# A change to a kernel

A Trainium2 kernel in Tile for eight cores. Each change is traced through the code before it is run; then its result is given, and at the end why.

## The inputs

From the reference program:

~~~python
D_MODEL = 1024
BATCH = 1
SEQ = 512
DEPTH = 1
MIX_WIDTH = D_MODEL
POOL_WIDTH = MIX_WIDTH // 2
SGU_WIDTH = MIX_WIDTH - POOL_WIDTH
POOL_WINDOWS = (2, 4, 8, 16)
N_POOL_GROUPS = len(POOL_WINDOWS)
POOL_GROUP_DIM = POOL_WIDTH // N_POOL_GROUPS
SGU_HEADS = 4
SGU_HEAD_DIM = SGU_WIDTH // SGU_HEADS
SGU_CHUNK = 128
IN_WIDTH = POOL_WIDTH + 2 * SGU_WIDTH
PEER_HEADS = 8
PEER_N_KEYS = 128
PEER_N_EXPERTS = PEER_N_KEYS * PEER_N_KEYS
PEER_D_QUERY = 256
PEER_D_HALF = PEER_D_QUERY // 2
PEER_TOPK = 16
PEER_TOKEN_BLOCK = 128
NORM_EPS = 1e-6
kernel_name = "hybrid_pool_sgu_peer_block"
_drawn_inputs = setup_float32
def setup_float32(seed: int = 0) -> dict:
    key = jax.random.key(0)
    ks = jax.random.split(key, 20)
    f32 = jnp.float32
    L = DEPTH
    def nrm(k, shape, scale):
        return jax.random.normal(k, shape, f32) * scale
    def gain(k, shape):
        return 1.0 + 0.02 * jax.random.normal(k, shape, f32)
    return {
        "x": jax.random.normal(ks[0], (BATCH, SEQ, D_MODEL), f32),
        "norm_mix": gain(ks[1], (L, D_MODEL)),
        "w_in": nrm(ks[2], (L, D_MODEL, IN_WIDTH), D_MODEL ** -0.5),
        "pool_w": nrm(ks[3], (L, N_POOL_GROUPS, POOL_GROUP_DIM, POOL_GROUP_DIM), POOL_GROUP_DIM ** -0.5),
        "pool_scale": gain(ks[4], (L, N_POOL_GROUPS, POOL_GROUP_DIM)),
        "sgu_ln_g": gain(ks[5], (L, SGU_HEADS, SGU_HEAD_DIM)),
        "sgu_ln_b": nrm(ks[6], (L, SGU_HEADS, SGU_HEAD_DIM), 0.02),
        "sgu_w": nrm(ks[7], (L, SGU_HEADS, SGU_CHUNK, SGU_CHUNK), SGU_CHUNK ** -0.5),
        "sgu_b": gain(ks[8], (L, SGU_HEADS, SGU_CHUNK)),
        "out_norm_pool": gain(ks[9], (L, POOL_WIDTH)),
        "out_norm_sgu": gain(ks[10], (L, SGU_WIDTH)),
        "w_out": nrm(ks[11], (L, MIX_WIDTH, D_MODEL), MIX_WIDTH ** -0.5),
        "norm_ffn": gain(ks[12], (L, D_MODEL)),
        "peer_wq": nrm(ks[13], (L, D_MODEL, PEER_HEADS * PEER_D_QUERY), D_MODEL ** -0.5),
        "peer_keys": nrm(ks[14], (L, 2, PEER_N_KEYS, PEER_D_HALF), PEER_D_HALF ** -0.5),
        "peer_u": nrm(ks[15], (L, PEER_N_EXPERTS, D_MODEL), D_MODEL ** -0.5),
        "peer_v": nrm(ks[16], (L, PEER_N_EXPERTS, D_MODEL), PEER_TOPK ** -0.5),
        "norm_final": gain(ks[17], (D_MODEL,)),
    }
def setup_float32(seed=0):
    import zlib
    import numpy as np
    out = dict(_drawn_inputs(seed))
    spreads = {}
    factors = {'norm_mix': 2.708,
     'pool_scale': 13.423,
     'sgu_ln_g': 32.23,
     'sgu_ln_b': 31.297,
     'sgu_b': 24.341,
     'out_norm_pool': 13.339,
     'out_norm_sgu': 12.338,
     'norm_ffn': 14.993,
     'norm_final': 8.3}
    for name, (base, spread) in spreads.items():
        noise = np.random.default_rng([zlib.crc32(name.encode()), seed]).standard_normal(out[name].shape)
        drawn = base * np.exp(spread * noise) if base else spread * noise
        out[name] = __import__('jax').numpy.asarray(drawn.astype(out[name].dtype))
    for name, factor in factors.items():
        out[name] = (out[name] * factor).astype(out[name].dtype)
    return out
def setup_inputs():
    return {k: jnp.asarray(v).astype(jnp.bfloat16) for k, v in setup_float32(0).items()}
~~~

## The kernel

This version passes the check below.

~~~python
import contextlib
import numpy as np
import ml_dtypes
import concourse.bass as bass
from concourse import mybir
from concourse.replica_groups import get_hbm_peer
F = mybir.ActivationFunctionType
A = mybir.AluOpType
BF = mybir.dt.bfloat16
F32 = mybir.dt.float32
I32 = mybir.dt.int32
GROUPS = [list(range(8))]
EPS = 1e-6
CH = ("core_a", "core_b", "hbm")
WINS = (2, 4, 8, 16)
def input_shard_spec():
    pair = {nm: (None, "hbm", None) for nm in ("sgu_ln_g", "sgu_ln_b", "pool_scale", "sgu_b")}
    return {
        "peer_u": (None, CH, None),
        "peer_v": (None, CH, None),
        "peer_wq": (None, None, CH),
        "sgu_w": (None, "hbm", None, None),
        "pool_w": (None, "hbm", None, None),
        "out_norm_pool": (None, "hbm"),
        "out_norm_sgu": (None, "hbm"),
        **pair,
    }
def _tables():
    tab = np.zeros((8, 128, 768), np.float32)
    for c in range(8):
        start = c // 2 * 128
        tok = [(c % 2 * 64 + i) % 128 for i in range(128)]
        at = {t: i for i, t in enumerate(tok)}
        for i, t in enumerate(tok):
            for g in range(2):
                w = WINS[c % 2 * 2 + g]
                cnt = min(start + t + 1, w)
                for back in range(cnt):
                    if t >= back:
                        tab[c, at[t - back], g * 128 + i] += 1.0 / cnt
                    else:
                        tab[c, 16 + t - back, 512 + g * 128 + i] += 1.0 / cnt
                tab[c, i, g * 128 + i] -= 1.0
            for k, q in enumerate(tok):
                tab[c, k, 256 + i] = q <= t
            tab[c, t, 384 + i] = 1.0
    return tab.reshape(8 * 128, 768).astype(ml_dtypes.bfloat16)
def _statics():
    st = np.zeros((128, 323), np.float32)
    st[:, 0:128] = np.eye(128)
    for p in range(128):
        if p < 64:
            st[p, 128 + p // 4 * 4:128 + p // 4 * 4 + 4] = 1.0 / 1024
        st[p, 192 + 3 + 4 * (p % 16)] = 1.0
        st[p, 259 + p % 64] = 1.0
    return st.astype(ml_dtypes.bfloat16)
class InOrder:
    def __init__(self, engine, keep):
        self.engine, self.keep = engine, keep
    def __getattr__(self, name):
        call = getattr(self.engine, name)
        def run(*args, **kwargs):
            inst = call(*args, **kwargs)
            self.keep(inst)
            return inst
        return run
def kernel(tc, ins, outs):
    nc = tc.nc
    out = outs[0]
    x = ins["x"][0]
    tab_d = nc.inline_tensor(_tables(), name="tab")
    st_d = nc.inline_tensor(_statics(), name="stat")
    x1_d = nc.dram_tensor("x1_d", [64, 1024], F32)
    def behind(a, b):
        tc.add_manual_dep(a.ins, b.ins.name, mybir.DependencyInfo(mybir.DependencyClass.NoSync, mybir.DependencyReason.SCHED_ONLY), reason="queue order")
    last = {}
    def seq(queue, first, end=None):
        if queue in last:
            behind(first, last[queue])
        last[queue] = end or first
    pe = InOrder(nc.tensor, lambda inst: seq("PE", inst))
    dve = InOrder(nc.vector, lambda inst: seq("DVE", inst))
    act_e = InOrder(nc.scalar, lambda inst: seq("ACT", inst))
    def after(dma, inst):
        tc.add_manual_dep(dma.ins, inst.ins.name, mybir.DependencyInfo(mybir.DependencyClass.Sync, mybir.DependencyReason.DATA), reason="load order")
    with contextlib.ExitStack() as es:
        cp = es.enter_context(tc.sbuf_pool(name="cp", bufs=1))
        wk = es.enter_context(tc.sbuf_pool(name="wk", bufs=2))
        big = es.enter_context(tc.sbuf_pool(name="big", bufs=8))
        pp = es.enter_context(tc.psum_pool(name="pp", bufs=2))
        stat = cp.tile([128, 323], BF, name="stat")
        nc.scalar.dma_start(out=stat[:], in_=st_d[:, :])
        ident = stat[:, 0:128]
        vec0 = cp.tile([8, 128], BF, name="vec0")
        nc.sync.dma_start(out=vec0[:], in_=ins["norm_mix"][0].rearrange("(k p) -> k p", p=128))
        pid = nc.sync.partition_id()
        own0 = pid * 64
        xc = wk.tile([128, 1024], BF, name="xc", tag="t2")
        nc.sync.dma_start(out=xc[0:64, :], in_=x[bass.ds(own0, 64), :])
        wi = ins["w_in"][0].rearrange("(k p) n -> p k n", p=128)
        w_vp = big.tile([128, 2, 8, 256], BF, name="w_vp", tag="b8")
        w_v, w_p = w_vp[:, 0], w_vp[:, 1]
        w_u = big.tile([128, 8, 256], BF, name="w_u", tag="b8")
        apid = nc.scalar.partition_id()
        nc.scalar.dma_start(out=xc[64:128, :], in_=x[bass.ds(((apid // 2) * 2 + (apid + 1) % 2) * 64, 64), :])
        h256 = (pid % 2) * 256
        nc.sync.dma_start(out=w_v[:, 0:4, :], in_=wi[:, 0:4, bass.ds(h256 + 1024, 256)])
        xh = wk.tile([16, 1024], BF, name="xh", tag="t2")
        nc.scalar.dma_start(out=xh[:], in_=x[bass.ds(((apid // 2 + 3) % 4) * 128 + 112, 16), :])
        nc.scalar.dma_start(out=w_v[:, 4:8, :], in_=wi[:, 4:8, bass.ds((apid % 2) * 256 + 1024, 256)])
        nc.scalar.preload_act_table(F.Gelu)
        nc.sync.dma_start(out=w_p[:], in_=wi[:, :, bass.ds(h256, 256)])
        tab = cp.tile([128, 768], BF, name="tab")
        nc.sync.dma_start(out=tab[:], in_=tab_d[bass.ds(pid * 128, 128), :])
        ws = cp.tile([128, 2, 2, 64], BF, name="ws")
        wsv = ins["sgu_w"][0].rearrange("h t s -> t h s")
        for a in range(2):
            nc.sync.dma_start(out=ws[:, :, a, :], in_=wsv[:, :, bass.ds(((pid + a) % 2) * 64, 64)])
        nc.sync.dma_start(out=w_u[:], in_=wi[:, :, bass.ds(h256 + 512, 256)])
        wpool = cp.tile([128, 2, 128], BF, name="wpool")
        nc.sync.dma_start(out=wpool[:], in_=ins["pool_w"][0].rearrange("g c d -> c g d"))
        w_o = big.tile([128, 4, 1024], BF, name="w_o", tag="b8")
        wo = ins["w_out"][0].rearrange("(k p) n -> p k n", p=128)
        for i in range(2):
            nc.sync.dma_start(out=w_o[:, 2 * i:2 * i + 2, :], in_=wo[:, bass.ds((pid % 2) * 2 + 4 * i, 2), :])
        vecf = cp.tile([8, 128], BF, name="vecf")
        nc.sync.dma_start(out=vecf[:], in_=ins["norm_ffn"][0].rearrange("(k p) -> k p", p=128))
        xr2 = cp.tile([128, 512], BF, name="xr2")
        for n in range(2):
            nc.sync.dma_start(out=xr2[64 * n:64 * n + 64, :], in_=x[bass.ds(own0, 64), n * 512:(n + 1) * 512])
        wq = wk.tile([128, 8, 256], BF, name="wq", tag="t4", bufs=1)
        keys = cp.tile([128, 2, 128], BF, name="keys")
        nc.sync.dma_start(out=wq[:], in_=ins["peer_wq"][0].rearrange("(k p) n -> p k n", p=128))
        nc.sync.dma_start(out=keys[:], in_=ins["peer_keys"][0].rearrange("p k d -> k p d"))
        VO = {}
        vecs = cp.tile([12, 128], BF, name="vecs")
        o = 0
        for nm, n in (("sgu_ln_g", 2), ("sgu_ln_b", 2), ("pool_scale", 2), ("out_norm_pool", 2), ("out_norm_sgu", 2), ("sgu_b", 2)):
            VO[nm] = o
            src = ins[nm][0]
            if len(src.shape) == 1:
                src = src.rearrange("(k p) -> k p", p=128)
            nc.gpsimd.dma_start(out=vecs[o:o + n, :], in_=src)
            o += n
        NV = o
        uv = ins["peer_u"][0].rearrange("(a b) d -> b a d", b=128)
        vv = ins["peer_v"][0].rearrange("(a b) d -> b a d", b=128)
        uT = cp.tile([128, 16, 8, 128], BF, name="uT")
        u_nat = [big.tile([128, 4, 1024], BF, name=f"u_nat{i}", tag="b8") for i in range(4)]
        v_sb = []
        def load_u(i, lo=0, hi=4):
            return nc.sync.dma_start(out=u_nat[i][:, lo:hi], in_=uv[:, 4 * i + lo:4 * i + hi, :])
        def load_v(i):
            t = big.tile([128, 4, 1024], BF, name=f"v_sb{i}", tag="b8")
            v_sb.append(t)
            return nc.sync.dma_start(out=t[:], in_=vv[:, 4 * i:4 * i + 4, :])
        ones = cp.tile([128, 128], BF, name="ones")
        nc.vector.memset(ones[:], 1.0)
        onesf = cp.tile([128, 128], F32, name="onesf")
        nc.vector.memset(onesf[:], 0.5)
        twin = cp.tile([128, 2, 64], F32, name="twin")
        nc.gpsimd.tensor_scalar(twin[:], stat[:, 259:323].unsqueeze(1).to_broadcast([128, 2, 64]), 1.0 / 1024, None, op0=A.mult)
        eye = cp.tile([128, 128], F32, name="eye")
        nc.gpsimd.tensor_copy(eye[:], ident)
        mhalf = cp.tile([128, 8], F32, name="mhalf")
        nc.vector.memset(mhalf[:], -0.5)
        iota_k = cp.tile([128, 128], I32, name="iota_k")
        nc.gpsimd.iota(iota_k[:], [[1, 128]], channel_multiplier=0)
        def rstd(dst, ss, scale, rows, eng=nc.vector):
            tmp = wk.tile([128, 8], F32, name="rs_t")
            n = ss.shape[-1]
            eng.tensor_scalar(tmp[0:rows, 0:n], ss, scale, EPS, op0=A.mult, op1=A.add)
            return nc.gpsimd.tensor_tensor(dst, tmp[0:rows, 0:n], mhalf[0:rows, 0:n], op=A.pow)
        def gain(nm, n):
            return gains[:, VO[nm]:VO[nm] + n]
        def per_part(g, n):
            return g.unsqueeze(2).to_broadcast([128, g.shape[-1], n])
        def spin(n):
            idle = pp.tile([128, 512], F32, name="idle", tag="tp")
            for _ in range(n):
                pe.matmul(idle[:], lhsT=ones[:], rhs=ones[:].unsqueeze(1).to_broadcast([128, 4, 128]), start=True, stop=True)
        spin(8)
        pv0 = pp.tile([128, 8], BF, name="pv0", tag="tp")
        pe.transpose(pv0[:], vec0[:], ident[0:8, 0:8])
        g_mix = cp.tile([128, 8], F32, name="g_mix")
        dve.tensor_copy(g_mix[:], pv0[:])
        eps_t = cp.tile([128, 1], F32, name="eps_t")
        nc.gpsimd.memset(eps_t[:], EPS)
        ssx = cp.tile([128, 2], F32, name="ssx")
        ivx = cp.tile([128, 2], F32, name="ivx")
        sqx = wk.tile([128, 1024], BF, name="sqx", tag="sq")
        act_e.activation(sqx[:], xc[:], F.Square, accum_out=ssx[:, 0:1])
        sqh = wk.tile([16, 1024], BF, name="sqh", tag="sq")
        act_e.activation(sqh[:], xh[:], F.Square, accum_out=ssx[0:16, 1:2])
        pt = pp.tile([128, 8, 128], BF, name="pt", tag="tp")
        pth = pp.tile([128, 8, 16], BF, name="pth", tag="g")
        hv = cp.tile([128, 8, 128], BF, name="hv")
        hh = cp.tile([128, 8, 16], BF, name="hh")
        for k in range(8):
            pe.transpose(pt[:, k, :], xc[:, k * 128:(k + 1) * 128], ident)
        for k in range(8):
            pe.transpose(pth[:, k, :], xh[:, k * 128:(k + 1) * 128], ident[0:16, 0:16])
        spin(2)
        for j in range(2):
            ks = slice(4 * j, 4 * j + 4)
            dve.tensor_tensor(hv[:, ks], pt[:, ks], per_part(g_mix[:, ks], 128), op=A.mult)
        rstd(ivx[:, 0:1], ssx[:, 0:1], 1.0 / 1024, 128, dve)
        dve.tensor_tensor(hh[:], pth[:], per_part(g_mix[:], 16), op=A.mult)
        rstd(ivx[0:16, 1:2], ssx[0:16, 1:2], 1.0 / 1024, 16, dve)
        def swap(cc, sem, dst, src):
            for arm in tc.SwitchCoreId([mybir.EngineType.Pool], n=128):
                peer = get_hbm_peer(arm.pa)
                assert peer.peer_dma_mask == 0xFFFF
                cc.remote_dma(dst, src, remote_sem=sem, pid=peer.peer_pid, routing_id=peer.peer_routing_id, dma_engine_mask=peer.peer_dma_mask)
            cc.wait_inc(sem, 16, acquire=[dst])
        pz = pp.tile([128, 256], F32, name="pz", tag="mm", bufs=4)
        for k in range(8):
            pe.matmul(pz[:], lhsT=hv[:, k, :], rhs=w_v[:, k, :], start=k == 0, stop=k == 7)
        gv = wk.tile([128, 2, 128], F32, name="gv", bufs=1)
        act_e.activation(gv[:].rearrange("p h c -> p (h c)"), pz[:], F.Gelu, scale=ivx[:, 0:1])
        pz2 = pp.tile([128, 256], F32, name="pz2", tag="mm", bufs=4)
        for k in range(8):
            pe.matmul(pz2[:], lhsT=hv[:, k, :], rhs=w_p[:, k, :], start=k == 0, stop=k == 7)
        pzh = pp.tile([16, 256], F32, name="pzh", tag="g")
        for k in range(8):
            pe.matmul(pzh[:], lhsT=hh[:, k, :], rhs=w_p[:, k, :], start=k == 0, stop=k == 7)
        p_sb = wk.tile([128, 256], BF, name="p_sb", bufs=1)
        act_e.activation(p_sb[:], pz2[:], F.Copy, scale=ivx[:, 0:1])
        ph_sb = wk.tile([16, 256], BF, name="ph_sb", bufs=1)
        act_e.activation(ph_sb[:], pzh[:], F.Copy, scale=ivx[0:16, 1:2])
        st = wk.tile([128, 2, nc.vector.BN_STATS_DIM], F32, name="st", bufs=1)
        ag = wk.tile([128, 2, nc.vector.BN_AGGR_DIM], F32, name="ag", bufs=1)
        for h in range(2):
            dve.bn_stats(st[:, h, :], gv[:, h, :])
        for h in range(2):
            dve.bn_aggr(ag[:, h, :], st[:, h, :])
        riv = wk.tile([128, 2], F32, name="riv", bufs=1)
        rstd(riv[:], ag[:, :, 1], 1.0, 128, dve)
        pv = pp.tile([128, NV], BF, name="pv", tag="tp")
        pe.transpose(pv[:], vecs[0:NV, :], ident[0:NV, 0:NV])
        pw = pp.tile([128, 2, 128], BF, name="pw", tag="tp")
        for h in range(2):
            pe.transpose(pw[:, h, :], ws[:, h].rearrange("t a s -> t (a s)"), tab[:, 384:512])
        gains = cp.tile([128, NV], F32, name="gains")
        dve.tensor_copy(gains[:], pv[:])
        wsT = cp.tile([128, 2, 128], BF, name="wsT")
        dve.tensor_tensor(wsT[:], pw[:], tab[:, 256:384].unsqueeze(1).to_broadcast([128, 2, 128]), op=A.mult)
        bsb = cp.tile([128, 2], BF, name="bsb")
        dve.tensor_copy(bsb[:], gain("sgu_b", 2))
        gp = cp.tile([128, 2], F32, name="gp")
        dve.tensor_tensor(gp[:], gain("pool_scale", 2), gain("out_norm_pool", 2), op=A.mult)
        pd = pp.tile([128, 2, 128], F32, name="pd", tag="mm", bufs=4)
        for g in range(2):
            pe.matmul(pd[:, g, :], lhsT=p_sb[:, g * 128:(g + 1) * 128], rhs=tab[:, g * 128:(g + 1) * 128], start=True, stop=False)
            pe.matmul(pd[:, g, :], lhsT=ph_sb[:, g * 128:(g + 1) * 128], rhs=tab[0:16, 512 + g * 128:640 + g * 128], start=False, stop=True)
        dT = wk.tile([128, 2, 128], BF, name="dT", bufs=1)
        act_e.copy(dT[:], pd[:])
        px = pp.tile([128, 2, 2, 128], F32, name="px", tag="mm", bufs=4)
        pe.matmul(px[:, 0], lhsT=ones[:], rhs=wsT[:], start=True, stop=True)
        for h in range(2):
            pe.matmul(px[:, 1, h], lhsT=bsb[:, h:h + 1].to_broadcast([128, 128]), rhs=tab[:, 384:512], start=True, stop=True)
        vn = wk.tile([128, 2, 128], BF, name="vn", bufs=1)
        for h in range(2):
            dve.tensor_scalar(vn[:, h, :], gv[:, h, :], ag[:, h, 0:1], riv[:, h:h + 1], op0=A.subtract, op1=A.mult)
        Xb = cp.tile([128, 2, 128], F32, name="Xb")
        dve.tensor_tensor(Xb[:], px[:, 0], per_part(gain("sgu_ln_b", 2), 128), op=A.mult)
        dve.tensor_tensor(Xb[:], Xb[:], px[:, 1], op=A.add)
        pu = pp.tile([128, 256], F32, name="pu", tag="mm", bufs=4)
        for k in range(8):
            pe.matmul(pu[:], lhsT=hv[:, k, :], rhs=w_u[:, k, :], start=k == 0, stop=k == 7)
        gu = wk.tile([128, 256], F32, name="gu", bufs=1)
        act_e.activation(gu[:], pu[:], F.Gelu, scale=ivx[:, 0:1])
        pa = pp.tile([128, 2, 128], F32, name="pa", tag="mm", bufs=4)
        for g in range(2):
            pe.matmul(pa[:, g, :], lhsT=wpool[:, g, :], rhs=dT[:, g, :], start=True, stop=True)
        pm = pp.tile([128, 2, 128], F32, name="pm", tag="mm", bufs=4)
        for h in range(2):
            pe.matmul(pm[:, h, :], lhsT=vn[:, h, :], rhs=wsT[:, h, :], start=True, stop=True)
        pgu = pp.tile([128, 2, 128], F32, name="pgu", tag="tp")
        for h in range(2):
            pe.transpose(pgu[:, h, :], gu[:, h * 128:(h + 1) * 128], eye[:])
        spin(3)
        mixT = cp.tile([128, 4, 128], BF, name="mixT")
        sqT = cp.tile([128, 4, 128], BF, name="sqT")
        ym = wk.tile([128, 2, 128], F32, name="ym", bufs=1)
        for h in range(2):
            dve.scalar_tensor_tensor(ym[:, h, :], pm[:, h, :], gain("sgu_ln_g", 2)[:, h:h + 1], Xb[:, h, :], op0=A.mult, op1=A.add)
        dve.tensor_tensor(mixT[:, 0:2, :], pa[:], per_part(gp[:], 128), op=A.mult)
        dve.tensor_tensor(ym[:], ym[:], pgu[:], op=A.mult)
        dve.tensor_tensor(mixT[:, 2:4, :], ym[:], per_part(gain("out_norm_sgu", 2), 128), op=A.mult)
        for g in range(2):
            act_e.activation(sqT[:, g, :], pa[:, g, :], F.Square, scale=gain("pool_scale", 2)[:, g:g + 1])
        act_e.activation(sqT[:, 2:4, :], ym[:], F.Square)
        rv = [cp.tile([128, 257], F32, name=f"rv{i}") for i in range(2)]
        sent = [cp.tile([128, 257], F32, name=f"sent{i}") for i in range(2)]
        ssr = cp.tile([128, 2], F32, name="ssr")
        ssr2 = cp.tile([128, 2], F32, name="ssr2")
        inv2 = cp.tile([128, 2], F32, name="inv2")
        def sum_sq(i):
            pss = pp.tile([128, 2], F32, name="pss", tag="g")
            for o in (1, 0):
                for n in range(2):
                    for g in range(2):
                        pe.matmul(pss[64 * n:64 * n + 64, o:o + 1], lhsT=sqT[:, 2 * i + g, 64 * o:64 * o + 64], rhs=ones[:, 0:1], start=g == 0, stop=g == 1)
            dve.tensor_copy(sent[i][:, 256:257], pss[:, 1:2])
            dve.tensor_scalar(ssr[:, i:i + 1], pss[:, 0:1], 1.0 / 512, EPS, op0=A.mult, op1=A.add)
        def close_sum(i):
            dve.scalar_tensor_tensor(ssr2[:, i:i + 1], rv[i][:, 256:257], 1.0 / 512, ssr[:, i:i + 1], op0=A.mult, op1=A.add)
            if i == 0:
                nc.gpsimd.tensor_tensor(inv2[:, i:i + 1], ssr2[:, i:i + 1], mhalf[:, 0:1], op=A.pow)
            else:
                act_e.activation(ssr2[:, i:i + 1], ssr2[:, i:i + 1], F.Sqrt)
                dve.reciprocal(inv2[:, i:i + 1], ssr2[:, i:i + 1])
        def project(i, o):
            po = pp.tile([128, 512], F32, name="po", tag="mm", bufs=4)
            for n in range(2):
                for g in range(2):
                    pe.matmul(po[64 * n:64 * n + 64, :], lhsT=mixT[:, 2 * i + g, 64 * o:64 * o + 64], rhs=w_o[:, 2 * i + g, n * 512:(n + 1) * 512], start=g == 0, stop=o == 1 and g == 1)
            return po
        def add_other(po, i):
            pe.matmul(po[:], lhsT=ident, rhs=rv[i][:, 0:256].bitcast(BF), start=False, stop=True)
        x1 = wk.tile([128, 512], F32, name="x1", bufs=1)
        hall = cp.tile([128, 8, 8, 64], BF, name="hall")
        with tc.collective(replica_groups=GROUPS, shared_outs=[rv[0][:], rv[1][:], hall[:]], sems=3) as cc:
            sum_sq(0)
            po = project(0, 1)
            act_e.copy(sent[0][:, 0:256].bitcast(BF), po[:])
            swap(cc, cc.sems[0], rv[0][:], sent[0][:])
            sum_sq(1)
            po = project(1, 1)
            gate = nc.scalar.copy(sent[1][:, 0:256].bitcast(BF), po[:])
            seq("ACT", gate)
            swap(cc, cc.sems[1], rv[1][:], sent[1][:])
            seq("ACT", nc.scalar.preload_act_table(F.Sqrt))
            pp1 = project(0, 0)
            pvf = pp.tile([128, 8], BF, name="pvf", tag="g")
            pe.transpose(pvf[:], vecf[:], ident[0:8, 0:8])
            g_ffn = cp.tile([128, 8], F32, name="g_ffn")
            dve.tensor_copy(g_ffn[:], pvf[:])
            ps1 = project(1, 0)
            add_other(pp1, 0)
            add_other(ps1, 1)
            spin(6)
            close_sum(0)
            dve.scalar_tensor_tensor(x1[:], pp1[:], inv2[:, 0:1], xr2[:], op0=A.mult, op1=A.add)
            close_sum(1)
            dve.scalar_tensor_tensor(x1[:], ps1[:], inv2[:, 1:2], x1[:], op0=A.mult, op1=A.add)
            after(load_u(0), gate)
            sqn = wk.tile([128, 1024], BF, name="sqn", tag="sq")
            ssn = cp.tile([128, 1], F32, name="ssn")
            act_e.activation(sqn[:, 0:512], x1[:], F.Square, accum_out=ssn[:])
            px1 = pp.tile([128, 4, 2, 64], F32, name="px1", tag="tp")
            for k in range(4):
                pe.transpose(px1[:, k].rearrange("p n t -> p (n t)"), x1[:, k * 128:(k + 1) * 128], eye[:])
            x1g = wk.tile([128, 8, 64], F32, name="x1g", tag="h")
            dve.tensor_tensor(x1g[:].rearrange("p (n k) t -> p k n t", n=2), px1[:], g_ffn[:].rearrange("p (n k) -> p k n", n=2).unsqueeze(3).to_broadcast([128, 4, 2, 64]), op=A.mult)
            spin(1)
            pn2 = pp.tile([128, 1], F32, name="pn2", tag="g")
            pe.matmul(pn2[:], lhsT=twin[:].rearrange("p n t -> p (n t)"), rhs=ssn[:], start=True, stop=True)
            rms_n = cp.tile([128, 1], F32, name="rms_n")
            act_e.activation(rms_n[:], pn2[:], F.Sqrt, bias=eps_t[:])
            dve.reciprocal(rms_n[:], rms_n[:])
            dgs = cp.tile([128, 64], F32, name="dgs")
            dve.tensor_scalar(dgs[:], stat[:, 259:323], rms_n[:], None, op0=A.mult)
            spin(3)
            ivn = pp.tile([128, 64], F32, name="ivn", tag="g")
            pe.matmul(ivn[:], lhsT=onesf[:], rhs=dgs[:], start=True, stop=True)
            h2T = cp.tile([128, 8, 64], BF, name="h2T")
            h2T_op = dve.tensor_tensor(h2T[:], x1g[:], ivn[:].unsqueeze(1).to_broadcast([128, 8, 64]), op=A.mult)
            mark = cp.tile([1, 1], F32, name="mark")
            recv = cc.sems[2]
            n = cc.remote_dma_broadcast_einops(hall[:], h2T[:], remote_sem=recv, repeat="R p k t -> S p R k t")
            cc.wait_inc(recv, n, acquire=[hall[:]])
            marked = nc.gpsimd.memset(mark[:], 0.0)
            behind(marked, cc.last_trigger)
        pk = pp.tile([128, 2, 128], BF, name="pk", tag="g")
        pw_ = []
        for p in range(2):
            pe.transpose(pk[:, p, :], keys[:, p, :], ident)
        keysT = cp.tile([128, 2, 128], BF, name="keysT")
        seq("ACT", nc.scalar.copy(keysT[:], pk[:]))
        wqT = []
        for p in range(2):
            pt = pp.tile([128, 8, 128], BF, name="ptw", tag="tp")
            for k in range(8):
                pe.transpose(pt[:, k, :], wq[:, k, p * 128:(p + 1) * 128], ident)
            wqT.append(wk.tile([128, 8, 128], BF, name="wqT"))
            if p == 0:
                act_e.copy(wqT[p][:], pt[:])
            else:
                dve.tensor_copy(wqT[p][:], pt[:])
        wqk = cp.tile([128, 8, 2, 128], BF, name="wqk")
        for p in range(2):
            for j in range(2):
                pq = pp.tile([128, 4, 128], F32, name="pq", tag="mm", bufs=4)
                for k in range(4):
                    m = nc.tensor.matmul(pq[:, k, :], lhsT=wqT[p][:, 4 * j + k, :], rhs=keysT[:, p, :], start=True, stop=True)
                    if k % 3 == 0:
                        seq("PE", m)
                seq("ACT", nc.scalar.copy(wqk[:, 4 * j:4 * j + 4, p, :], pq[:]))
        def u_transposes(e):
            pt = pp.tile([128, 8, 128], BF, name="ptu", tag="tp")
            for k in range(8):
                m = nc.tensor.transpose(pt[:, k, :], u_nat[e // 4][:, e % 4, k * 128:(k + 1) * 128], ident)
                if k % 7 == 0:
                    seq("PE", m)
            if e % 2 == 0 or e >= 4:
                seq("ACT", nc.scalar.copy(uT[:, e], pt[:]))
            else:
                seq("DVE", nc.vector.tensor_copy(uT[:, e], pt[:]))
        act = cp.tile([128, 16, 4, 8, 16], BF, name="act")
        def expert_block(e):
            pa_ = pp.tile([128, 512], F32, name="pa_", tag="mm", bufs=4)
            for k in range(8):
                m = nc.tensor.matmul(pa_[:], lhsT=uT[:, e, k, :], rhs=hall[:, :, k, :], start=k == 0, stop=k == 7)
                if k % 7 == 0:
                    seq("PE", m)
            seq("ACT", nc.scalar.activation(act[:, e].rearrange("p i r t -> p r i t"), pa_[:].rearrange("p (r i t) -> p r i t", r=8, i=4), F.Gelu))
        for e in range(2):
            u_transposes(e)
        seq("ACT", nc.scalar.preload_act_table(F.Gelu))
        sk = cp.tile([128, 4, 2, 128], I32, name="sk")
        first_q = None
        for tt in range(4):
            ht = wk.tile([128, 8, 2, 64], BF, name="ht", tag="h")
            nc.vector.tensor_copy(ht[:], hall[:, 2 * tt:2 * tt + 2].rearrange("p r k t -> p k r t"))
            psc = pp.tile([128, 2, 128], F32, name="psc", tag="mm", bufs=4)
            for k in range(8):
                m = nc.tensor.matmul(psc[:], lhsT=ht[:, k].rearrange("p r t -> p (r t)"), rhs=wqk[:, k], start=k == 0, stop=k == 7)
                first_q = first_q or m
                if k % 7 == 0:
                    seq("PE", m)
            nc.vector.scalar_tensor_tensor(sk[:, tt], psc[:].bitcast(I32), -128, iota_k[:].unsqueeze(1).to_broadcast([128, 2, 128]), op0=A.bitwise_and, op1=A.bitwise_or)
        for i in (1, 2, 3):
            after(load_u(i), marked)
        for n in range(2):
            after(nc.sync.dma_start(out=x1_d[:, n * 512:(n + 1) * 512], in_=x1[64 * n:64 * n + 64, :]), first_q)
        for i in (0, 1, 2):
            after(load_v(i), first_q)
        xr = cp.tile([64, 4, 256], F32, name="xr")
        nc.sync.dma_start(out=xr[:], in_=x1_d[:, :].rearrange("(i t) (c f) -> (t c) i f", i=4, c=4))
        nf = cp.tile([64, 256], BF, name="nf")
        nc.sync.dma_start(out=nf[:], in_=ins["norm_final"].rearrange("(o c f) -> o c f", o=1, c=4).to_broadcast([16, 4, 256]))
        blk = cp.tile([64, 64], F32, name="blk")
        nc.gpsimd.tensor_copy(blk[:], stat[0:64, 128:192])
        u_transposes(2)
        expert_block(0)
        u_transposes(3)
        expert_block(1)
        u_transposes(4)
        u_transposes(5)
        expert_block(2)
        u_transposes(6)
        V = cp.tile([128, 4, 2, 16], F32, name="V")
        for tt in range(4):
            for p in range(2):
                row = sk[:, tt, p, :].bitcast(F32)
                nc.vector.max(V[:, tt, p, 0:8], row)
                rep = wk.tile([128, 128], F32, name="rep", bufs=3)
                nc.vector.match_replace(rep[:], V[:, tt, p, 0:8], row, -3.0e38)
                nc.vector.max(V[:, tt, p, 8:16], rep[:])
        GR = ((0, 1, 0, 16), (1, 3, 16, 8), (4, 4, 40, 3), (8, 8, 52, 1))
        NC_ = 60
        mneg = wk.tile([128, 4], F32, name="mneg", bufs=1)
        nc.vector.tensor_tensor(mneg[:], V[:, :, 0, 0], V[:, :, 1, 0], op=A.add)
        v1c = wk.tile([128, 4, 16], F32, name="v1c", bufs=1)
        nc.vector.tensor_tensor(v1c[:], V[:, :, 0, :], mneg[:].unsqueeze(2).to_broadcast([128, 4, 16]), op=A.subtract)
        Vi = V[:].bitcast(I32)
        ia = wk.tile([128, 4, 16], I32, name="ia", bufs=1)
        ib = wk.tile([128, 4, 16], I32, name="ib", bufs=1)
        nc.vector.tensor_scalar(ia[:], Vi[:, :, 0, :], 127, 7, op0=A.bitwise_and, op1=A.logical_shift_left)
        nc.vector.tensor_scalar(ib[:], Vi[:, :, 1, :], 127, None, op0=A.bitwise_and)
        cand = wk.tile([128, 4, NC_], F32, name="cand", bufs=1)
        code = wk.tile([128, 4, NC_], I32, name="code", bufs=1)
        for (i0, ni, o, nj) in GR:
            def grp(t, first):
                if first:
                    return t[:, :, i0:i0 + ni].unsqueeze(3).to_broadcast([128, 4, ni, nj])
                return t[:, :, 0:nj].unsqueeze(2).to_broadcast([128, 4, ni, nj])
            dst = cand[:, :, o:o + ni * nj].rearrange("p t (i j) -> p t i j", j=nj)
            nc.vector.tensor_tensor(dst, grp(v1c, True), grp(V[:, :, 1, :], False), op=A.add)
            dsc = code[:, :, o:o + ni * nj].rearrange("p t (i j) -> p t i j", j=nj)
            nc.vector.tensor_tensor(dsc, grp(ia, True), grp(ib, False), op=A.bitwise_or)
        ec = wk.tile([128, 4 * NC_], F32, name="ec", bufs=1)
        seq("ACT", nc.scalar.activation(ec[:], cand[:].rearrange("p t c -> p (t c)"), F.Exp))
        expert_block(3)
        u_transposes(7)
        u_transposes(8)
        expert_block(4)
        u_transposes(9)
        pkd = wk.tile([128, 4, NC_], I32, name="pkd", bufs=1)
        nc.vector.scalar_tensor_tensor(pkd[:].rearrange("p t c -> p (t c)"), ec[:].bitcast(I32), -16384,
                                       code[:].rearrange("p t c -> p (t c)"), op0=A.bitwise_and, op1=A.bitwise_or)
        P16 = wk.tile([128, 4, 16], F32, name="P16", bufs=1)
        for tt in range(4):
            row = pkd[:, tt, :].bitcast(F32)
            nc.vector.max(P16[:, tt, 0:8], row)
            rep = wk.tile([128, NC_], F32, name="rep2", bufs=3)
            nc.vector.match_replace(rep[:], P16[:, tt, 0:8], row, -1.0)
            nc.vector.max(P16[:, tt, 8:16], rep[:])
        Pi = P16[:].bitcast(I32)
        gi = wk.tile([128, 4, 16], I32, name="gi", bufs=1)
        nc.vector.tensor_scalar(gi[:], Pi, -16384, None, op0=A.bitwise_and)
        Z = wk.tile([128, 4], F32, name="Z", bufs=1)
        nc.vector.tensor_reduce(Z[:], gi[:].bitcast(F32), axis=mybir.AxisListType.X, op=A.add)
        rz = wk.tile([128, 4], F32, name="rz", bufs=1)
        nc.vector.reciprocal(rz[:], Z[:])
        ab = wk.tile([128, 2, 4, 16], I32, name="ab", bufs=1)
        nc.vector.tensor_scalar(ab[:, 0], Pi, 7, 127, op0=A.logical_shift_right, op1=A.bitwise_and)
        nc.vector.tensor_scalar(ab[:, 1], Pi, 127, None, op0=A.bitwise_and)
        rt = wk.tile([128, 4, 3, 16], BF, name="rt", bufs=1)
        nc.vector.tensor_copy(rt[:, :, 0:2, :].rearrange("p t v k -> p v t k"), ab[:])
        nc.vector.tensor_tensor(rt[:, :, 2, :], gi[:].bitcast(F32), rz[:].unsqueeze(2).to_broadcast([128, 4, 16]), op=A.mult)
        prt = pp.tile([48, 4, 128], BF, name="prt", tag="tp")
        for tt in range(4):
            seq("PE", nc.tensor.transpose(prt[:, tt, :], rt[:, tt].rearrange("p v k -> p (v k)"), ident))
        rT = cp.tile([48, 512], BF, name="rT")
        nc.vector.tensor_copy(rT[:], prt[:].rearrange("p t c -> p (t c)"))
        own = cp.tile([128, 3, 64], BF, name="own")
        with tc.collective(replica_groups=GROUPS, shared_outs=[own[:]], sems=1) as cc:
            (recv,) = cc.sems
            n = cc.remote_dma_broadcast_einops(own[:], rT[:], remote_sem=recv, rearrange="R (v k) (S t) -> S (R k) v t", sizes=dict(k=16))
            cc.wait_inc(recv, n, acquire=[own[:]])
        iota2 = cp.tile([128, 128, 16], BF, name="iota2")
        io = nc.gpsimd.iota(iota2[:], [[1, 128], [0, 16]], channel_multiplier=0, allow_small_or_imprecise_dtypes=True)
        after(io, h2T_op)
        RL = [big.tile([128, 2, 128, 16], BF, name=f"RL{j}", tag="b8") for j in range(2)]
        gr2 = [big.tile([128, 2, 8, 16, 16], BF, name=f"gr{j}", tag="b8") for j in range(2)]
        gr = [gr2[j // 2][:, j % 2] for j in range(4)]
        for e in range(5, 9):
            expert_block(e)
            u_transposes(e + 5)
        with tc.collective(replica_groups=GROUPS, shared_outs=[g[:] for g in gr2], sems=4) as cc:
            for j in range(4):
                rl = RL[j % 2]
                ov = own[:, :, 16 * j:16 * j + 16]
                seq("DVE", nc.vector.tensor_tensor(rl[:, 0], iota2[:], ov[:, 0].unsqueeze(1).to_broadcast([128, 128, 16]), op=A.is_equal))
                seq("DVE", nc.vector.tensor_tensor(rl[:, 1], iota2[:], ov[:, 1].unsqueeze(1).to_broadcast([128, 128, 16]), op=A.is_equal))
                seq("DVE", nc.vector.tensor_tensor(rl[:, 1], rl[:, 1], ov[:, 2].unsqueeze(1).to_broadcast([128, 128, 16]), op=A.mult))
                gs = wk.tile([128, 128, 16], BF, name="gs")
                for q in range(4):
                    pg = pp.tile([128, 4, 128], F32, name="pg", tag="g")
                    for t in range(4):
                        m = nc.tensor.matmul(pg[:, t, :], lhsT=rl[:, 1, :, 4 * q + t], rhs=rl[:, 0, :, 4 * q + t], start=True, stop=True)
                        if t % 3 == 0:
                            seq("PE", m)
                    ev = nc.scalar.copy(gs[:, :, 4 * q:4 * q + 4], pg[:].rearrange("p t a -> p a t"))
                    seq("ACT", ev)
                    if (j, q) == (1, 0):
                        after(load_v(3), ev)
                    if q % 2 == 1 and 2 * j + q // 2 < 7:
                        e = 9 + 2 * j + q // 2
                        if e < 11:
                            u_transposes(e + 5)
                        expert_block(e)
                n = cc.remote_dma_broadcast_einops(gr[j], gs[:], remote_sem=cc.sems[j], rearrange="R p (S a) t -> S p R a t")
                cc.wait_inc(cc.sems[j], n, acquire=[gr[j]])
        fin = [RL[i // 2][0:64, i % 2].rearrange("p (r x) t -> p r (x t)", r=8) for i in range(4)]
        pos2 = [wk.tile([128, 1024], BF, name=f"pos{i}", tag="t2") for i in range(2)]
        parts = [uT[0:64, 2 * i:2 * i + 2].rearrange("p e k (o c) -> p (e k o c)", o=1).rearrange("p (r f) -> p r f", r=8) for i in range(3)]
        parts3 = uT[:, 6].rearrange("p k c -> p (k c)")
        outv = out[0].rearrange("(r i t) (c f) -> i (t c) r f", r=8, i=4, c=4)
        seq("ACT", nc.scalar.preload_act_table(F.Sqrt))
        def tail(cc, i):
            if i < 3:
                y = wk.tile([64, 256], F32, name="y")
                dve.tensor_reduce(y[:], parts[i].rearrange("p r f -> p f r"), axis=mybir.AxisListType.X, op=A.add)
                dve.tensor_tensor(y[:], y[:], xr[:, i, :], op=A.add)
            else:
                y = pp.tile([64, 256], F32, name="py", tag="g")
                nc.tensor.matmul(y[:], lhsT=eye[0:64, 0:64], rhs=xr[:, i, :], start=True, stop=False)
                for c in range(4):
                    nc.tensor.matmul(y[:], lhsT=stat[:, 195 - c:259 - c], rhs=parts3[:, c * 256:(c + 1) * 256], start=False, stop=c == 3)
            sq = wk.tile([64, 256], BF, name="sqy")
            ss = wk.tile([64, 1], F32, name="ssy")
            nc.scalar.activation(sq[:], y[:], F.Square, accum_out=ss[:])
            pn = pp.tile([64, 1], F32, name="pn", tag="tp")
            m2 = nc.tensor.matmul(pn[:], lhsT=blk[:], rhs=ss[:], start=True, stop=True)
            rms = wk.tile([64, 1], F32, name="rms")
            nc.scalar.activation(rms[:], pn[:], F.Sqrt, bias=eps_t[0:64, :])
            yo = wk.tile([64, 256], BF, name="yo")
            dve.reciprocal(rms[:], rms[:])
            dve.scalar_tensor_tensor(yo[:], y[:], rms[:], nf[:], op0=A.mult, op1=A.mult)
            n = cc.remote_dma_broadcast_einops(fin[i], yo[:], remote_sem=cc.sems[5 + i], repeat="R p f -> S p R f")
            cc.wait_inc(cc.sems[5 + i], n, acquire=[fin[i]])
            nc.sync.dma_start(out=outv[i], in_=fin[i])
            return m2
        def send(cc, sem, dst, src, pattern, **kw):
            n = cc.remote_dma_broadcast_einops(dst, src, remote_sem=sem, rearrange=pattern, **kw)
            cc.wait_inc(sem, n, acquire=[dst])
        with tc.collective(replica_groups=GROUPS, shared_outs=parts + [parts3] + [t[:] for t in RL], sems=9) as cc:
            for i in range(4):
                for e in range(16):
                    a_ = act[:, e, i]
                    dve.tensor_tensor(a_, a_, gr[i][:, :, e, :], op=A.mult)
                pos = pos2[i % 2]
                for n in range(2):
                    pv_ = pp.tile([128, 512], F32, name="pv_", tag="mm", bufs=4)
                    for e in range(16):
                        mv = nc.tensor.matmul(pv_[:], lhsT=act[:, e, i].rearrange("p r t -> p (r t)"), rhs=v_sb[e // 4][:, e % 4, n * 512:(n + 1) * 512], start=e == 0, stop=e == 15)
                        if i and (n, e) == (1, 8):
                            behind(mv, pn_mm)
                    cs = slice(n * 512, (n + 1) * 512)
                    if (i, n) == (3, 1):
                        nc.scalar.copy(pos[:, 512:768], pv_[:, 0:256])
                        dve.tensor_copy(pos[:, 768:1024], pv_[:, 256:512])
                    else:
                        nc.scalar.copy(pos[:, cs], pv_[:])
                    if i and n == 0:
                        pn_mm = tail(cc, i - 1)
                    if i == 3:
                        send(cc, cc.sems[3 + n], parts3[:, cs], pos[:, cs], "R (S t) f -> S (R t) f")
                if i < 3:
                    send(cc, cc.sems[i], parts[i], pos[:], "R (S t) (c f) -> S (t c) R f", sizes=dict(c=4))
            tail(cc, 3)
~~~

## The check

Each version is built for the chip and then run in the instruction-level simulator with its race detector on. The run must end, and the outputs must be finite and agree with the reference within bounds. A version can fail by a data race, a semaphore race, a deadlock, NaN or inf, wrong values, a read of memory that it has not written, or a refusal by the build. The simulator fills memory that was never written with NaN and refuses most reads of bytes that still belong to an earlier tile. Tile gives a tile its slot at its first write; tiles of one tag take their slots in the order in which the code first writes them, while other ready work may be reordered; a deadlock over slots is found when the kernel is built.

## Change 1, to the kernel above

~~~diff
--- before.py
+++ after.py
@@ -123,11 +123,14 @@
         wo = ins["w_out"][0].rearrange("(k p) n -> p k n", p=128)
         for i in range(2):
             nc.sync.dma_start(out=w_o[:, 2 * i:2 * i + 2, :], in_=wo[:, bass.ds((pid % 2) * 2 + 4 * i, 2), :])
-        vecf = cp.tile([8, 128], BF, name="vecf")
-        nc.sync.dma_start(out=vecf[:], in_=ins["norm_ffn"][0].rearrange("(k p) -> k p", p=128))
+        vecf = cp.tile([128, 64], BF, name="vecf")
+        nc.gpsimd.memset(vecf[:], 0.0)
+        for q in range(4):
+            nc.sync.dma_start(out=vecf[32 * q:32 * q + 4, :], in_=ins["norm_ffn"][0].rearrange("(m y) -> m y", y=64)[4 * q:4 * q + 4])
         xr2 = cp.tile([128, 512], BF, name="xr2")
         for n in range(2):
-            nc.sync.dma_start(out=xr2[64 * n:64 * n + 64, :], in_=x[bass.ds(own0, 64), n * 512:(n + 1) * 512])
+            for k in range(2):
+                nc.sync.dma_start(out=xr2[64 * n:64 * n + 64, 256 * k:256 * k + 256].rearrange("t (q y) -> t q y", q=4), in_=x[bass.ds(own0, 64), :].rearrange("t (q m y) -> m t q y", q=4, m=4)[2 * n + k])
         wq = wk.tile([128, 8, 256], BF, name="wq", tag="t4", bufs=1)
         keys = cp.tile([128, 2, 128], BF, name="keys")
         nc.sync.dma_start(out=wq[:], in_=ins["peer_wq"][0].rearrange("(k p) n -> p k n", p=128))
@@ -143,13 +146,15 @@
             nc.gpsimd.dma_start(out=vecs[o:o + n, :], in_=src)
             o += n
         NV = o
-        uv = ins["peer_u"][0].rearrange("(a b) d -> b a d", b=128)
+        uv = ins["peer_u"][0].rearrange("(r j) (q c) -> q j r c", j=32, q=4)
         vv = ins["peer_v"][0].rearrange("(a b) d -> b a d", b=128)
-        uT = cp.tile([128, 16, 8, 128], BF, name="uT")
+        uT = cp.tile([128, 16, 4, 128], F32, name="uT")
         u_nat = [big.tile([128, 4, 1024], BF, name=f"u_nat{i}", tag="b8") for i in range(4)]
         v_sb = []
         def load_u(i, lo=0, hi=4):
-            return nc.sync.dma_start(out=u_nat[i][:, lo:hi], in_=uv[:, 4 * i + lo:4 * i + hi, :])
+            for q in range(4):
+                dma = nc.sync.dma_start(out=u_nat[i][32 * q:32 * q + 32, lo:hi].rearrange("j a (b c) -> j (a b) c", b=4), in_=uv[q, :, 16 * i + 4 * lo:16 * i + 4 * hi])
+            return dma
         def load_v(i):
             t = big.tile([128, 4, 1024], BF, name=f"v_sb{i}", tag="b8")
             v_sb.append(t)
@@ -315,7 +320,7 @@
             po = pp.tile([128, 512], F32, name="po", tag="mm", bufs=4)
             for n in range(2):
                 for g in range(2):
-                    pe.matmul(po[64 * n:64 * n + 64, :], lhsT=mixT[:, 2 * i + g, 64 * o:64 * o + 64], rhs=w_o[:, 2 * i + g, n * 512:(n + 1) * 512], start=g == 0, stop=o == 1 and g == 1)
+                    pe.matmul(po[64 * n:64 * n + 64, :].rearrange("t (k q y) -> t k q y", k=2, q=4), lhsT=mixT[:, 2 * i + g, 64 * o:64 * o + 64], rhs=w_o[:, 2 * i + g, :].rearrange("p (q n k y) -> p n k q y", q=4, n=2, k=2)[:, n], start=g == 0, stop=o == 1 and g == 1)
             return po
         def add_other(po, i):
             pe.matmul(po[:], lhsT=ident, rhs=rv[i][:, 0:256].bitcast(BF), start=False, stop=True)
@@ -333,10 +338,9 @@
             swap(cc, cc.sems[1], rv[1][:], sent[1][:])
             seq("ACT", nc.scalar.preload_act_table(F.Sqrt))
             pp1 = project(0, 0)
-            pvf = pp.tile([128, 8], BF, name="pvf", tag="g")
-            pe.transpose(pvf[:], vecf[:], ident[0:8, 0:8])
-            g_ffn = cp.tile([128, 8], F32, name="g_ffn")
-            dve.tensor_copy(g_ffn[:], pvf[:])
+            gf = cp.tile([128, 32], F32, name="gf")
+            dve.transpose(out=gf[:], in_=vecf[:].bitcast(F32))
+            g_ffn = gf[:, 0:4].bitcast(BF)
             ps1 = project(1, 0)
             add_other(pp1, 0)
             add_other(ps1, 1)
@@ -351,9 +355,9 @@
             act_e.activation(sqn[:, 0:512], x1[:], F.Square, accum_out=ssn[:])
             px1 = pp.tile([128, 4, 2, 64], F32, name="px1", tag="tp")
             for k in range(4):
-                pe.transpose(px1[:, k].rearrange("p n t -> p (n t)"), x1[:, k * 128:(k + 1) * 128], eye[:])
+                pe.transpose(px1[:, k].rearrange("p n t -> p (n t)"), x1[:].rearrange("p (k c s) -> p k s c", k=2, s=2)[:, k // 2, k % 2], eye[:])
             x1g = wk.tile([128, 8, 64], F32, name="x1g", tag="h")
-            dve.tensor_tensor(x1g[:].rearrange("p (n k) t -> p k n t", n=2), px1[:], g_ffn[:].rearrange("p (n k) -> p k n", n=2).unsqueeze(3).to_broadcast([128, 4, 2, 64]), op=A.mult)
+            dve.tensor_tensor(x1g[:].rearrange("p (n k) t -> p k n t", n=2), px1[:], g_ffn.rearrange("p (n k) -> p k n", n=2).unsqueeze(3).to_broadcast([128, 4, 2, 64]), op=A.mult)
             spin(1)
             pn2 = pp.tile([128, 1], F32, name="pn2", tag="g")
             pe.matmul(pn2[:], lhsT=twin[:].rearrange("p n t -> p (n t)"), rhs=ssn[:], start=True, stop=True)
@@ -384,35 +388,25 @@
             pt = pp.tile([128, 8, 128], BF, name="ptw", tag="tp")
             for k in range(8):
                 pe.transpose(pt[:, k, :], wq[:, k, p * 128:(p + 1) * 128], ident)
-            wqT.append(wk.tile([128, 8, 128], BF, name="wqT"))
-            if p == 0:
-                act_e.copy(wqT[p][:], pt[:])
-            else:
-                dve.tensor_copy(wqT[p][:], pt[:])
+            wqT.append(wk.tile([128, 4, 256], BF, name="wqT"))
+            (act_e.copy if p == 0 else dve.tensor_copy)(
+                wqT[p][:].rearrange("c m (q y) -> c q m y", q=4), pt[:].rearrange("c a b -> c (a b)").rearrange("c (q m y) -> c q m y", q=4, m=4))
         wqk = cp.tile([128, 8, 2, 128], BF, name="wqk")
         for p in range(2):
             for j in range(2):
                 pq = pp.tile([128, 4, 128], F32, name="pq", tag="mm", bufs=4)
                 for k in range(4):
-                    m = nc.tensor.matmul(pq[:, k, :], lhsT=wqT[p][:, 4 * j + k, :], rhs=keysT[:, p, :], start=True, stop=True)
+                    m = nc.tensor.matmul(pq[:, k, :], lhsT=wqT[p][:, 2 * j + k // 2].rearrange("c (x s) -> c s x", s=2)[:, k % 2], rhs=keysT[:, p, :], start=True, stop=True)
                     if k % 3 == 0:
                         seq("PE", m)
                 seq("ACT", nc.scalar.copy(wqk[:, 4 * j:4 * j + 4, p, :], pq[:]))
         def u_transposes(e):
-            pt = pp.tile([128, 8, 128], BF, name="ptu", tag="tp")
-            for k in range(8):
-                m = nc.tensor.transpose(pt[:, k, :], u_nat[e // 4][:, e % 4, k * 128:(k + 1) * 128], ident)
-                if k % 7 == 0:
-                    seq("PE", m)
-            if e % 2 == 0 or e >= 4:
-                seq("ACT", nc.scalar.copy(uT[:, e], pt[:]))
-            else:
-                seq("DVE", nc.vector.tensor_copy(uT[:, e], pt[:]))
+            seq("DVE", nc.vector.transpose(out=uT[:, e].rearrange("p m (b j) -> p b m j", b=4), in_=u_nat[e // 4][:, e % 4, :].bitcast(F32).rearrange("p (b m i) -> p b m i", b=4, m=4)))
         act = cp.tile([128, 16, 4, 8, 16], BF, name="act")
         def expert_block(e):
             pa_ = pp.tile([128, 512], F32, name="pa_", tag="mm", bufs=4)
             for k in range(8):
-                m = nc.tensor.matmul(pa_[:], lhsT=uT[:, e, k, :], rhs=hall[:, :, k, :], start=k == 0, stop=k == 7)
+                m = nc.tensor.matmul(pa_[:], lhsT=uT[:, e, k // 2, :].bitcast(BF).rearrange("p (c s) -> p s c", s=2)[:, k % 2], rhs=hall[:, :, k, :], start=k == 0, stop=k == 7)
                 if k % 7 == 0:
                     seq("PE", m)
             seq("ACT", nc.scalar.activation(act[:, e].rearrange("p i r t -> p r i t"), pa_[:].rearrange("p (r i t) -> p r i t", r=8, i=4), F.Gelu))
@@ -434,7 +428,8 @@
         for i in (1, 2, 3):
             after(load_u(i), marked)
         for n in range(2):
-            after(nc.sync.dma_start(out=x1_d[:, n * 512:(n + 1) * 512], in_=x1[64 * n:64 * n + 64, :]), first_q)
+            for k in range(2):
+                after(nc.sync.dma_start(out=x1_d[:, :].rearrange("t (q m y) -> m t q y", q=4, m=4)[2 * n + k], in_=x1[64 * n:64 * n + 64, 256 * k:256 * k + 256].rearrange("t (q y) -> t q y", q=4)), first_q)
         for i in (0, 1, 2):
             after(load_v(i), first_q)
         xr = cp.tile([64, 4, 256], F32, name="xr")
@@ -444,13 +439,9 @@
         blk = cp.tile([64, 64], F32, name="blk")
         nc.gpsimd.tensor_copy(blk[:], stat[0:64, 128:192])
         u_transposes(2)
-        expert_block(0)
         u_transposes(3)
-        expert_block(1)
-        u_transposes(4)
-        u_transposes(5)
-        expert_block(2)
-        u_transposes(6)
+        for e in range(3):
+            expert_block(e)
         V = cp.tile([128, 4, 2, 16], F32, name="V")
         for tt in range(4):
             for p in range(2):
@@ -483,11 +474,10 @@
             nc.vector.tensor_tensor(dsc, grp(ia, True), grp(ib, False), op=A.bitwise_or)
         ec = wk.tile([128, 4 * NC_], F32, name="ec", bufs=1)
         seq("ACT", nc.scalar.activation(ec[:], cand[:].rearrange("p t c -> p (t c)"), F.Exp))
-        expert_block(3)
-        u_transposes(7)
-        u_transposes(8)
-        expert_block(4)
-        u_transposes(9)
+        for e in range(4, 8):
+            u_transposes(e)
+        for e in range(3, 6):
+            expert_block(e)
         pkd = wk.tile([128, 4, NC_], I32, name="pkd", bufs=1)
         nc.vector.scalar_tensor_tensor(pkd[:].rearrange("p t c -> p (t c)"), ec[:].bitcast(I32), -16384,
                                        code[:].rearrange("p t c -> p (t c)"), op0=A.bitwise_and, op1=A.bitwise_or)
@@ -527,9 +517,10 @@
         RL = [big.tile([128, 2, 128, 16], BF, name=f"RL{j}", tag="b8") for j in range(2)]
         gr2 = [big.tile([128, 2, 8, 16, 16], BF, name=f"gr{j}", tag="b8") for j in range(2)]
         gr = [gr2[j // 2][:, j % 2] for j in range(4)]
-        for e in range(5, 9):
+        for e in range(8, 11):
+            u_transposes(e)
+        for e in range(6, 9):
             expert_block(e)
-            u_transposes(e + 5)
         with tc.collective(replica_groups=GROUPS, shared_outs=[g[:] for g in gr2], sems=4) as cc:
             for j in range(4):
                 rl = RL[j % 2]
@@ -537,6 +528,9 @@
                 seq("DVE", nc.vector.tensor_tensor(rl[:, 0], iota2[:], ov[:, 0].unsqueeze(1).to_broadcast([128, 128, 16]), op=A.is_equal))
                 seq("DVE", nc.vector.tensor_tensor(rl[:, 1], iota2[:], ov[:, 1].unsqueeze(1).to_broadcast([128, 128, 16]), op=A.is_equal))
                 seq("DVE", nc.vector.tensor_tensor(rl[:, 1], rl[:, 1], ov[:, 2].unsqueeze(1).to_broadcast([128, 128, 16]), op=A.mult))
+                if j < 2:
+                    for e in range(11 + 3 * j, 14 + 2 * j):
+                        u_transposes(e)
                 gs = wk.tile([128, 128, 16], BF, name="gs")
                 for q in range(4):
                     pg = pp.tile([128, 4, 128], F32, name="pg", tag="g")
@@ -550,15 +544,13 @@
                         after(load_v(3), ev)
                     if q % 2 == 1 and 2 * j + q // 2 < 7:
                         e = 9 + 2 * j + q // 2
-                        if e < 11:
-                            u_transposes(e + 5)
                         expert_block(e)
                 n = cc.remote_dma_broadcast_einops(gr[j], gs[:], remote_sem=cc.sems[j], rearrange="R p (S a) t -> S p R a t")
                 cc.wait_inc(cc.sems[j], n, acquire=[gr[j]])
         fin = [RL[i // 2][0:64, i % 2].rearrange("p (r x) t -> p r (x t)", r=8) for i in range(4)]
         pos2 = [wk.tile([128, 1024], BF, name=f"pos{i}", tag="t2") for i in range(2)]
-        parts = [uT[0:64, 2 * i:2 * i + 2].rearrange("p e k (o c) -> p (e k o c)", o=1).rearrange("p (r f) -> p r f", r=8) for i in range(3)]
-        parts3 = uT[:, 6].rearrange("p k c -> p (k c)")
+        parts = [uT[0:64, 2 * i:2 * i + 2].rearrange("p e m c -> p (e m c)").bitcast(BF).rearrange("p (r f) -> p r f", r=8) for i in range(3)]
+        parts3 = uT[:, 6].rearrange("p m c -> p (m c)").bitcast(BF)
         outv = out[0].rearrange("(r i t) (c f) -> i (t c) r f", r=8, i=4, c=4)
         seq("ACT", nc.scalar.preload_act_table(F.Sqrt))
         def tail(cc, i):
~~~

### Trace

1. Hunks in order.
- `vecf` becomes [128,64] BF: a gpsimd memset, then four 4-row loads at partitions 32q.
- `xr2` loads become four DMAs with permuted columns.
- `uv` is regrouped as "q j r c"; `uT` becomes F32 [128,16,4,128]; `load_u` issues four DMAs and returns the last.
- `project` permutes the `w_o` columns and the `po` view.
- `pvf` (tag "g") and the copy into `g_ffn` become a DVE transpose into `gf`, with `g_ffn` a bitcast slice.
- `px1` transposes read strided `x1`; the `x1g` multiply takes a BF gain.
- `wqT` becomes [128,4,256] with a permuted copy, and its `lhsT` reads step 2.
- `u_transposes` moves from PE (tag "tp") to one DVE transpose; `expert_block` reads `uT` bitcast.
- `x1_d` stores become four.
- The `u_transposes` and `expert_block` calls are rescheduled.
- `parts` and `parts3` are bitcast.

2. Channel order of `gf`. Row 32q+m of `vecf` holds `norm_ffn[256q+64m+y]`. As F32 it has 32 words, and word i is y=2i, 2i+1. A 32×32 block transpose gives `gf[32q+i, m]`. `gf[:, 0:4].bitcast(BF)` at column 2m+s is then channel 256q+64m+2i+s. For q=3, m=3, i=31, s=1 this is 768+192+63=1023, the last channel. Call this map D(p=32q+i, k=2m+s). Rows 4..31 of each quadrant are read by the transpose; `nc.gpsimd.memset(vecf[:], 0.0)` writes them, so nothing unwritten is read.

3. Does `x1` have the same order? `xr2[64n+t, 256k+64q+y]` takes "(q m y)" at m=2n+k, channel 256q+64(2n+k)+y. In `project`, "p (q n k y) -> p n k q y" with `[:, n]` gives 256q+128n+64k+y, the same channel, written at "t (k q y)" column 256k+64q+y. rhs and output are both [2,4,64] in the free dims, 512 columns and one bank. The received half is made by the same `project` on the peer, so `add_other` and `x1` agree.

4. The `px1` transposes. "(k c s)" with k=2, s=2 gives c=128; piece kk uses column 256(kk//2)+2c+kk%2. With c=32q+i that is 64q+2i+s inside half k. Stored at [kk, n], it lands in `x1g` at n*4+kk = 4n+2k+s = 2m+s on partition 32q+i. This equals D, and `g_ffn` rearranged "(n k)" lines up. Its BF values are the input values that the old F32 copy held. The sum of squares does not depend on column order, and `twin` still joins the two n halves.

5. Does `wqk` follow D? `pt[c, k, b]` flattened is channel 128k+b; split "(q m y)" it goes to `wqT[c, m, 64q+y]`. The matmul takes row 2j+k//2 and step s=k%2, so column x=32q+i is channel 256q+64m+2i+s, with m=2j+k//2. Output index 4j+k equals 2m+s. At j=1, k=3: m=3, s=1, index 7. It matches `hall`'s k. The copies have three free dims, [4,4,64], and the tile keeps 2048 bytes per partition.

6. Experts. `u_nat[i][32q+j, a, 256b+c]` receives row 32(16i+4a+b)+j, column 256q+c. That is expert 128(4i+a)+32b+j, block e=4i+a. Load shapes are [32,16,256] on both sides. The bitcast gives words "(b m i)": 256b+64m+2i. Each 32-word run is one block, and the output "p b m j" writes `uT[32q+i, e, m, 32b+j]`. The lhsT with row k//2 and step k%2 is D again for expert column 32b+j. For e=15 the last r is 48+12+3=63, row 2047 of this core's 2048, so no bound is passed.

7. Is a 4-byte DVE transpose legal, and are the bits safe? The Trainium skill's VectorE page gives a transpose of independent 32×32 blocks from SBUF to SBUF. Both operands here are SBUF, start at partition 0 and have inner runs of 32; only one tensor is read, so the two-input quadrant rule does not apply. The skill does not say how a 4-byte element is passed, though VectorE computes in fp32 and F32 to F32 needs no rounding. A pair's exponent comes from its high bf16, an ordinary finite value in these draws, so a NaN word is not expected. The memset words are zero. This stays a small residual doubt.

8. `after(load_u(i), marked)` now binds only the q=3 DMA; the other three may start earlier. Is anything unprotected? The slots: w_vp, w_u, w_o, u0..u3 and v0 are the first eight "b8" tiles, so u1..u3 need no prior release, and the transposes depend on each writing DMA by tile access. `u_nat0` likewise has its own slot. Only timing changes.

9. Coverage of `u_transposes`: 0,1; 2,3; 4..7; 8..10; j=0: range(11,14) gives 11,12,13; j=1: range(14,16) gives 14,15. All sixteen appear once. Expert blocks: 0..2, 3..5, 6..8, then j=0 9,10; j=1 11,12; j=2 13,14; j=3 15. Each follows its transpose in code: 11..13 precede j=1's use of 11 and 12, and 14, 15 precede j=2.

10. Could slots deadlock? If tiles go in first-write order and the sends are the first writes of the `gr2` tiles, v1 and v2 take two freed weight slots, RL0 the third, `gr2[0]` u0's (last read by 3), RL1 u1's (last read by 7), `load_v(3)` u2's (last read by 11, in j=0), `gr2[1]` u3's (15, in j=1, before j=2's send). If both `gr2` tiles take slots at collective entry, RL0 needs u1, RL1 needs u2 (11, queued ahead of RL1's writes), and v3 needs u3, whose transposes 14, 15 are queued before `ev` (1,0) and do not wait on v3. Both orders close.

11. Queue cycles. The DVE chain is RL0 writes (waiting on `own`), 11..13, RL1 writes, 14, 15. The PE path to `own` is the `prt` transposes, after `expert_block(5)`, which needs `uT` 5 from DVE, queued before RL0. No back edge exists. PSUM tags "tp" and "g" only lose tiles.

12. Final reuse. `parts[i]`: 2×4×128 F32 = 1024 words = 2048 BF = 8×256. `parts3`: 512 words = 1024 BF. Same bytes as before, blocks 0..6, all of whose matmul reads precede the sends in code, and `shared_outs` names them.

13. `x1_d`: four stores put channel 256q+64(2n+k)+y back into natural order and cover all sixteen 64-column strips. `xr`, `nf` and the output therefore need no permutation.

14. Space. `uT` stays 32768 bytes. `vecf` goes 256 to 128; `g_ffn` 32 to `gf` 128. The net is 32 bytes less, so even a nearly full SBUF is not overrun by this change.

15. Weighing: every consumer uses the one map D, coverage is complete and slots release in code order. The riskiest new access is the transpose into `uT[:, e].rearrange("p m (b j) -> p b m j", b=4)`; it closes by the `lhsT` line with "p (c s) -> p s c" and `k // 2`. The forecast is a pass, with the residual risk in builder rules for that transpose or for the bitcasts.

Verdict before the run: it passes the check (chance of passing: 85 in 100).

### Result

The version passed the check.

## Why change 1 passed

A near version read memory that it had not written, or went out of bounds:

~~~text
concourse.bass_interp.WorkerFailure: Worker process crashed during simulation: 1 (exit code 1), 2 (exit code 1), 3 (exit code 1), 4 (exit code 1), 5 (exit code 1), 6 (exit code 1), 7 (exit code 1), 8 (exit code 1)
Worker 1 raised ValueError: vecf_136: access pattern [[2048, 4], [1, 256]] at element offset 0, with 2-byte elements, spans bytes [0, 512) of each partition, counted from the tensor's first byte there, but the tensor's bytes there are [0, 128). On trn2 a run past the end does not wrap into the next partition: it lands on whatever is allocated after the tensor in the same one. Keep the access inside the tensor, or allocate one tensor that covers the whole range
[cut]
~~~

From that version to this one:

~~~diff
--- before.py
+++ after.py
@@ -126,5 +126,6 @@
         vecf = cp.tile([128, 64], BF, name="vecf")
         nc.gpsimd.memset(vecf[:], 0.0)
-        nc.sync.dma_start(out=vecf[:].rearrange("(q m) y -> q m y", q=4)[:, 0:4, :], in_=ins["norm_ffn"][0].rearrange("(q m y) -> q m y", q=4, m=4))
+        for q in range(4):
+            nc.sync.dma_start(out=vecf[32 * q:32 * q + 4, :], in_=ins["norm_ffn"][0].rearrange("(m y) -> m y", y=64)[4 * q:4 * q + 4])
         xr2 = cp.tile([128, 512], BF, name="xr2")
         for n in range(2):
~~~

The four loads of `vecf` are where it could most easily have broken. The new layout needs four rows of `norm_ffn` at partitions 32q to 32q+3. The near version wrote them with one DMA through `vecf[:].rearrange("(q m) y -> q m y", q=4)[:, 0:4, :]`. That view makes q the leading dim, with a step of 32 rows (32 × 64 = 2048 elements), and leaves m as a later dim. The message prints this as `[[2048, 4], [1, 256]]`: m and y merged into one run of 256 elements, 512 bytes, in a partition where the tensor has 128. The message says that a run past the end does not wrap into the next partition, and the Trainium skill's DMA page gives the rule behind it: on the SBUF side the partition comes from dim 0 only, and later steps run on inside that partition.

The passing line `out=vecf[32 * q:32 * q + 4, :]` keeps the four partitions in dim 0, step one row, with 64 elements of 2 bytes, exactly 128 bytes. The memset writes the rows between.

The rest holds because `gf`, `x1g`, `wqk` and `uT` all use channel 256q+64m+2i+s at partition 32q+i, index 2m+s, so the contractions pair equal channels. `load_u` likewise blocks partitions with `u_nat[i][32 * q:32 * q + 32, lo:hi]`, one DMA per q.

The trace in hindsight. The forecast was right. Steps 2 to 6 decided it, by carrying one channel map through `gf`, `x1`, `wqk` and `uT`. The trace checked the rows and values of `vecf` but never tested its destination pattern against the rule on partitions, which is what the near version broke; step 6 matched the shapes of `load_u` without naming that rule either. The result settles step 7's doubt about 4-byte DVE transposes in the simulator only; a chip was not run. It also settles that the build found no slot cycle, which step 10 argued for two orders of taking slots.

To carry over. When a load is regrouped so that rows land in several partition blocks of an SBUF tile, check that each DMA's SBUF side keeps all its partitions in dim 0 and that the later dims stay within the tensor's bytes per partition.
